# A change to a kernel

A Trainium2 kernel in raw Bass. Each change is traced through the code before it is run; then its result is given, and at the end why.

## The inputs

From the reference program:

~~~python
D_MODEL = 1024
BATCH = 1
SEQ = 4096
DEPTH = 1
N_META = 16
N_Q_HEADS = 8
N_KV_HEADS = 2
HEAD_DIM = 64
Q_GROUP = N_Q_HEADS // N_KV_HEADS
ATTN_DIM = N_Q_HEADS * HEAD_DIM
KV_DIM = N_KV_HEADS * HEAD_DIM
WINDOW = 128
BLK = 128
PAD = BLK - N_META
N_BUCKETS = 32
MAX_DISTANCE = 128
CONV_CH = D_MODEL // 2
CONV_W = 3
IN_PROJ = ATTN_DIM + 2 * KV_DIM + 3 * CONV_CH
MIX_DIM = ATTN_DIM + CONV_CH
SPLITS = (ATTN_DIM, ATTN_DIM + KV_DIM, ATTN_DIM + 2 * KV_DIM,
          ATTN_DIM + 2 * KV_DIM + CONV_CH, ATTN_DIM + 2 * KV_DIM + 2 * CONV_CH)
N_GROUPS = 4
EXPERTS_PER_GROUP = 8
N_EXPERTS = N_GROUPS * EXPERTS_PER_GROUP
TOP_K = 2
D_EXPERT = D_MODEL // 2
MOE_BLK = 128
EPS = 1e-6
NEG_INF = -1e30
kernel_name = 'hymba_swa_sink_shortconv_hier_moe'
_drawn_inputs = setup_inputs
def setup_inputs(seed: int = 0) -> dict:
    key = jax.random.key(seed)
    ks = jax.random.split(key, 20)
    f32 = jnp.float32
    def nrm(k, shape, scale):
        return jax.random.normal(k, shape, f32) * scale
    def gain(k, shape):
        return 1.0 + 0.02 * jax.random.normal(k, shape, f32)
    return {
        'x': nrm(ks[0], (BATCH, SEQ, D_MODEL), 1.0),
        'meta_tokens': nrm(ks[1], (N_META, D_MODEL), 1.0),
        'rel_bias': nrm(ks[2], (N_BUCKETS, N_Q_HEADS), 0.2),
        'mix_norm_g': gain(ks[3], (DEPTH, D_MODEL)),
        'w_in': nrm(ks[4], (DEPTH, D_MODEL, IN_PROJ), D_MODEL ** -0.5),
        'q_norm_g': gain(ks[5], (DEPTH, HEAD_DIM)),
        'k_norm_g': gain(ks[6], (DEPTH, HEAD_DIM)),
        'attn_sinks': nrm(ks[7], (DEPTH, N_Q_HEADS), 0.5),
        'conv_w': nrm(ks[8], (DEPTH, CONV_W, CONV_CH), CONV_W ** -0.5),
        'attn_out_norm_g': gain(ks[9], (DEPTH, ATTN_DIM)),
        'conv_out_norm_g': gain(ks[10], (DEPTH, CONV_CH)),
        'w_out': nrm(ks[11], (DEPTH, MIX_DIM, D_MODEL), MIX_DIM ** -0.5),
        'ffn_norm_g': gain(ks[12], (DEPTH, D_MODEL)),
        'w_group_router': nrm(ks[13], (DEPTH, D_MODEL, N_GROUPS), D_MODEL ** -0.5),
        'b_group_router': nrm(ks[14], (DEPTH, N_GROUPS), 0.01),
        'w_expert_router': nrm(ks[15], (DEPTH, D_MODEL, N_GROUPS, EXPERTS_PER_GROUP), D_MODEL ** -0.5),
        'b_expert_router': nrm(ks[16], (DEPTH, N_GROUPS, EXPERTS_PER_GROUP), 0.01),
        'w_gate': nrm(ks[17], (DEPTH, N_EXPERTS, D_MODEL, D_EXPERT), D_MODEL ** -0.5),
        'w_up': nrm(ks[18], (DEPTH, N_EXPERTS, D_MODEL, D_EXPERT), D_MODEL ** -0.5),
        'w_down': nrm(ks[19], (DEPTH, N_EXPERTS, D_EXPERT, D_MODEL), D_EXPERT ** -0.5),
    }
def setup_inputs(seed=0):
    import zlib
    import numpy as np
    out = dict(_drawn_inputs(seed))
    spreads = {}
    factors = {'q_norm_g': 2.948,
     'k_norm_g': 2.941,
     'attn_sinks': 64.0,
     'attn_out_norm_g': 11.251,
     'conv_out_norm_g': 10.965,
     'b_group_router': 25.205,
     'b_expert_router': 21.337,
     'ffn_norm_g': 6.099}
    for name, (base, spread) in spreads.items():
        noise = np.random.default_rng([zlib.crc32(name.encode()), seed]).standard_normal(out[name].shape)
        drawn = base * np.exp(spread * noise) if base else spread * noise
        out[name] = __import__('jax').numpy.asarray(drawn.astype(out[name].dtype))
    for name, factor in factors.items():
        out[name] = (out[name] * factor).astype(out[name].dtype)
    return out
~~~

## The kernel

This version passes the check below. Parts that the changes do not touch are left out, as marked.

~~~python
import math
from contextlib import ExitStack
import numpy as np
import concourse.bass as bass
from concourse import mybir
ALU = mybir.AluOpType
ACT = mybir.ActivationFunctionType
F32 = mybir.dt.float32
F32R = mybir.dt.float32r
F16 = mybir.dt.float16
BF16 = mybir.dt.bfloat16
I32 = mybir.dt.int32
AX = mybir.AxisListType.X
RMAX = bass.bass_isa.ReduceOp.max
P = 128
# ... lines 16 to 26 left out
GROUPS, PER_GROUP, E = 4, 8, 32
DE = 512
KE = DE // P
# ... lines 30 to 32 left out
XS = 256.0
PS = 2.0 ** 14
# ... lines 35 to 37 left out
def constants():
# ... lines 39 to 42 left out
    c[:, C_W32:C_W32 + E] = np.arange(E, 0, -1)
    c[:, C_SLOT:C_SLOT + E] = np.arange(E) * CAP
# ... lines 45 to 57 left out
class Weights:
    def __init__(self, slots, n, cut):
        self.slots, self.n, self.cut = slots, n, cut
    def raw(self, k, lo=0, hi=None):
        return self.slots[:, k + 1, :].bitcast(F32)[:, lo:self.n if hi is None else hi]
    def cols(self, part):
        return (0, self.cut) if part == 0 else (self.cut, self.n)
    def half(self, which, k, c0, width):
        lo, hi = self.cols(int(c0 >= self.cut))
        at = 2 * lo + which * (hi - lo) + c0 - lo
# ... lines 68 to 70 left out
class Signal:
    def __init__(self, sem, per=1, first=1):
        self.sem, self.per, self.first = sem, per, first
    def at(self, t, part=None):
        part = self.per if part is None else part
        if isinstance(t, int):
            return self.per * (t - self.first) + part
        return t * self.per + (part - self.per * self.first)
def after(eng, signal, t, part=None):
    value = signal.at(t, part)
    if not isinstance(value, int) or value > 0:
        eng.wait_ge(signal.sem, value)
def hold(eng, passed):
    eng.sem_inc(passed, 1)
def build(nc, x, meta_tokens, rel_bias, mix_norm_g, w_in, q_norm_g, k_norm_g, attn_sinks, conv_w,
          attn_out_norm_g, conv_out_norm_g, w_out, ffn_norm_g, w_group_router, b_group_router,
          w_expert_router, b_expert_router, w_gate, w_up, w_down, consts, onehot, out):
    x2 = x.rearrange("b s d -> (b s) d")
    table = nc.dram_tensor("slot_table", [E * CAP, 2], I32).ap()
    hn_dram = nc.dram_tensor("hn_rows", [SEQ + P, D], F32).ap()
    u_dram = nc.dram_tensor("u_rows", [(TILES + 1) * P, CC], F32).ap()
    band_dram = nc.dram_tensor("band_rows", [P, HEADS * BW], F32).ap()
    def bcast(a, n, offset=0):
        return bass.AP(a.tensor, a.offset + offset, [[0, P], [1, n]])
    with ExitStack() as keep:
        def ksb(name, shape, dt):
            return keep.enter_context(nc.sbuf_tensor(name, shape, dt))
        cst = ksb("cst", [P, CW], F32)
        ident = cst[:, C_ID:C_ID + P]
        blocks_of = ksb("blocks_of", [P, 2 * E], I32)
# ... lines 101 to 113 stand in the diff
        rows_of_y = ksb("rows_of_y", [P, 1], I32)
        rt_stat = ksb("rt_stat", [P, 9], F32)
        own = ksb("own", [P, 2, 12], F32)
        with ExitStack() as ctx:
            mix, mixed = mixer(nc, ctx, locals())
        with ExitStack() as ctx:
            serve = experts(nc, ctx, locals())
        with nc.Block() as block:
            @block.sync
            def _(sp):
                mix["sync"](sp)
                serve["sync"](sp)
            @block.tensor
            def _(pe):
                mix["tensor"](pe)
                serve["tensor"](pe)
            @block.scalar
            def _(act):
                mix["scalar"](act)
                serve["scalar"](act)
            @block.gpsimd
            def _(pool):
                mix["gpsimd"](pool)
                serve["gpsimd"](pool)
            @block.vector
            def _(dve):
                mix["vector"](dve)
                serve["vector"](dve)
def mixer(nc, ctx, env):
    (x2, meta_tokens, rel_bias, mix_norm_g, w_in, q_norm_g, k_norm_g, attn_sinks, conv_w,
     attn_out_norm_g, conv_out_norm_g, w_out, ffn_norm_g, w_group_router, b_group_router,
     w_expert_router, b_expert_router, consts, onehot, out, table, hn_dram, u_dram, band_dram, bcast,
     cst, ident, blocks_of, held, wi_all, load_expert, raw, keep, rt_stat) = (env[n] for n in (
         "x2 meta_tokens rel_bias mix_norm_g w_in q_norm_g k_norm_g attn_sinks conv_w attn_out_norm_g "
         "conv_out_norm_g w_out ffn_norm_g w_group_router b_group_router w_expert_router b_expert_router "
         "consts onehot out table hn_dram u_dram band_dram bcast cst ident blocks_of held wi_all load_expert raw keep rt_stat").split())
    psA, psB, psC, psD, psE, psF, psG, psH = (env[f"ps{c}"] for c in "ABCDEFGH")
    def sb(name, shape, dt=F32):
        return ctx.enter_context(nc.sbuf_tensor(name, shape, dt))
    def sig(name, per=1, first=1):
        return Signal(keep.enter_context(nc.semaphore(name)), per, first)
    wo_all = sb("wo_all", [P, KD + 1, 2 * D], F16)
    w_in_split, w_out_split = Weights(wi_all, IN, O_C), Weights(wo_all, D, 512)
    RT = GROUPS + E
# ... lines 158 to 198 left out
    lgb, lm, cand = sb("lgb", [P, GROUPS + E]), sb("lm", [P, E]), sb("cand", [P, E])
    oh4, pen4 = sb("oh4", [P, GROUPS]), sb("pen4", [P, GROUPS])
    hot1, hot2, rank = sb("hot1", [P, E]), sb("hot2", [P, E]), sb("rank", [P, E])
    both16 = sb("both16", [P, E], F16)
    running = sb("running", [P, E])
# ... lines 204 to 255 left out
    l1_done, bound, all_bound, scaled, hi_done, lo_done = (
        {n: sig(f"{what}_{n}").sem for n in ("in", "out")} for what in
# ... lines 258 to 270 left out
    last = sig("last").sem
    planned = 17
    LAST = TILES
    def schedule(eng, body):
        for t in range(-2, 3):
            body(t)
        with eng.Fori(3, LAST - 1) as t:
            body(t)
    def live(t, lo, hi=TILES):
        return not isinstance(t, int) or lo <= t <= hi
    def sync(sp):
        def load_weights_in():
            for k in range(KD):
                sp.dma_start(w_in_split.raw(k), w_in[0, k * P:(k + 1) * P, :]).then_inc(w_chunk[k], 16)
        def load_weights_out():
            for k in range(KD):
                sp.dma_start(w_out_split.raw(k), w_out[0, k * P:(k + 1) * P, :]).then_inc(w_out_in, 16)
# ... lines 288 to 293 left out
        def load_small():
            sp.dma_start(sinks[:], bcast(attn_sinks, HEADS)).then_inc(small_in, 16)
            sp.dma_start(b_rt[:, 0:GROUPS], bcast(b_group_router, GROUPS)).then_inc(small_in, 16)
            sp.dma_start(b_rt[:, GROUPS:], bcast(b_expert_router, E)).then_inc(small_in, 16)
# ... lines 298 to 318 left out
        def load_x(t):
# ... lines 320 to 322 left out
            else:
                seen(x_hi_s, t - 1)
                seen(x_lo_s, t - 1)
                sp.dma_start(xt[:], x2[bass.ds((t - 1) * P, P), :]).then_inc(x_in.sem, 16)
        def load_residual(t):
# ... lines 328 to 330 left out
            sp.dma_start(xres[:], x2[bass.ds((t - 1) * P, P), :]).then_inc(xres_in.sem, 16)
        def turn_prob(t):
            seen(o_ps, t - 1)
            for g in range(2):
                half = slice(g * D, (g + 1) * D)
                for side, done in enumerate((p_hi, p_lo)):
                    turn(probT_in[g], t, both_probT[:, side, 4 * g:4 * g + 4].rearrange("p h c q -> p (h c) q"),
                         prob16[:, side, half], (done, t, g + 1))
        def store_h(t):
            seen(h_s, t)
            sp.dma_start(out[bass.ds((t - 1) * P, P), :], h[:]).then_inc(rows_out.sem, 16)
# ... lines 342 to 345 left out
        def store_hn(t):
            seen(hn_s, t)
            sp.dma_start(hn_dram[bass.ds((t - 1) * P, P), :], places(t)[2][:]).then_inc(hn_out.sem, 16)
# ... lines 349 to 361 left out
        def store_u(t):
            seen(u_s, t)
            sp.dma_start(u_dram[bass.ds(t * P, P), :], u[:]).then_inc(u_out.sem, 16)
# ... lines 365 to 367 left out
        def load_shifted(t):
            seen(u_out, t)
            seen(cv, t - 1, 5)
            for back in (1, 2):
                sp.dma_start(um[:, back - 1, :], u_dram[bass.ds(t * P - back, P), :]).then_inc(um_in.sem, 16)
        def body(t):
            first = isinstance(t, int)
# ... lines 375 to 379 left out
            if first and t == -2:
                load_weights_in()
                load_gains()
            if first and t == -1:
                load_weights_out()
                load_small()
            if first and t == 2:
# ... lines 387 to 399 left out
                turn_q(t + 1)
            if proj:
                turn_k(t + 1)
                store_u(t + 1)
            if attn:
                turn_a(t)
            if full:
                load_shifted(t + 1)
        schedule(sp, body)
        t = LAST
        turn_x(t)
        load_residual(t - 2)
        turn_prob(t - 1)
        turn_c(t - 1)
        turn_q(t)
        turn_k(t)
        store_h(t - 2)
        store_hn(t - 2)
        turn_hn(t - 2)
        store_u(t)
        turn_a(t - 1)
        load_shifted(t)
        load_residual(t - 1)
        turn_prob(t)
        turn_c(t)
        store_h(t - 1)
        store_hn(t - 1)
        turn_a(t)
        turn_hn(t - 1)
        store_h(t)
# ... lines 430 to 436 stand in the diff
        def split_mm(ps, left, name, n, fresh=False, chunks=range(KD), opens=0, closes=KD - 1):
            weights, width = splits[name], ps.shape[1]
            for k in chunks:
                if fresh:
                    part = 2 * k + 1 + int(n >= weights.cut)
                    pe.wait_ge(hi_done[name], part)
                    pe.wait_ge(lo_done[name], part)
                for j, (l, r) in enumerate(((0, 0), (0, 1), (1, 0))):
                    m = nc.tensor.matmul(ps, left[:, l, k, :], weights.half(r, k, n, width),
                                         start=(k == opens and j == 0), stop=(k == closes and j == 2))
            return m
        def first_projection():
            for k in range(KD):
                for signal, ps, n in ((pkv, psH[:, 0:256], O_K), (pc, psC[:, :], O_C), (ph, psD[:, :], O_H)):
                    m = split_mm(ps, both_xT, "in", n, True, (k,))
                    if k == KD - 1:
                        m.then_inc(signal.sem, 1)
        pe.wait_ge(hot_in, 32)
        for head in range(HEADS):
            pe.wait_ge(spread, 2 + head // 4)
            nc.tensor.matmul(banks[head][:, 0:BW], rbx[head // 4][0:BUCKETS + 1, head % 4 * P:(head % 4 + 1) * P], hot,
                             start=True, stop=True).then_inc(band_ps, 1)
        pe.wait_ge(cst_in, 16)
        def scores(t):
            after(pe, qT_in, t)
            after(pe, kT_in, t)
            after(pe, k_prev, t)
            after(pe, a_s, t - 1)
            for j, ps in enumerate((psA, psB, psC, psD)):
                first = isinstance(t, int) and t == 1
# ... lines 467 to 470 left out
                for i in range(2):
                    hd = 2 * j + i
                    for half in range(2):
                        m = nc.tensor.matmul(ps[:, i * 256:(i + 1) * 256], qT[:, hd, :],
                                             kT[:, half, hd // 4, :], start=(half == 0), stop=(half == 1 and not first))
                    if first:
# ... lines 477 to 604 left out
    def scalar(act):
        s = nc.scalar
        def rstd(signal, t, ss, ln, r, width, at=0):
            s.activation(ln, ss, ACT.Ln, bias=eps, scale=1.0 / width).then_inc(signal.sem, 1)
            after(act, signal, t, at + 1)
            s.activation(r, ln, ACT.Exp, scale=-0.5).then_inc(signal.sem, 1)
        def halve(signal, t, source, junk, ss, ln, r, rx, width, upper, done):
            s.activation(junk, source, ACT.Square, accum_out=ss).then_inc(signal.sem, 1)
# ... lines 613 to 615 left out
            s.activation(rx, r, ACT.Copy, scale=XS).then_inc(signal.sem, 1)
            after(act, signal, t, 4)
            s.activation(upper, source, ACT.Copy, scale=rx).then_inc(done.sem, 1)
        def bounds(n):
            unread = splits[n].slots[:, 0, 0:splits[n].n].bitcast(BF16)
            for k in range(KD):
# ... lines 622 to 627 left out
                s.activation(unread, splits[n].raw(k), ACT.Abs,
                             accum_out=l1[:, which_of[n], k:k + 1]).then_inc(l1_done[n], 1)
        def split_hi(n, chunks):
            w = splits[n]
            act.wait_ge(scaled[n], 1)
            for k in chunks:
                for part in range(2):
                    lo, hi = w.cols(part)
                    if k:
                        act.wait_ge(lo_done[n], 2 * (k - 1) + part + 1)
                    s.activation(w.half(0, k, lo, hi - lo), w.raw(k, lo, hi), ACT.Copy,
                                 scale=g_of[n][:, k:k + 1]).then_inc(hi_done[n], 1)
                if n == "in":
# ... lines 641 to 643 left out
                    s.activation(w_sq[:, k, :], w.half(0, k, O_V, KV * HD), ACT.Square, scale=2.0 ** -15).then_inc(v_sq, 1)
        s.preload_act_table_set("natural_log_exp_and_others")
        act.wait_ge(cst_in, 16)
        def weigh(t):
            for hd in range(HEADS):
                if hd % 2 == 0:
                    after(act, n_top, t, hd // 2 + 1)
                s.activation(prob[:, hd, :], prob[:, hd, :], ACT.Exp, bias=ntop[:, hd:hd + 1], scale=inv_s,
                             accum_out=psum_[:, hd:hd + 1]).then_inc(p_sb.sem, 1)
                if hd % 4 == 3:
# ... lines 654 to 656 left out
                    s.activation(prob16[:, 0, g * D:(g + 1) * D], prob_flat[:, g * D:(g + 1) * D], ACT.Copy,
                                 scale=PS).then_inc(p_hi.sem, 1)
# ... lines 659 to 672 left out
        def norm_h(t):
# ... lines 674 to 679 left out
            s.activation(upper.bitcast(BF16), h[:], ACT.Square, accum_out=ss_h).then_inc(h_rs.sem, 1)
# ... lines 681 to 683 left out
        def upper_hn(t):
            (upper, _), _, rows = places(t)
            after(act, hn_s, t)
            s.activation(upper, rows[:], ACT.Copy, scale=hn_scale).then_inc(hn_hi_s.sem, 1)
        def norm_q(t):
            after(act, pq, t)
            after(act, q_lo, t - 1)
            s.activation(qsq[:], psG[:, :], ACT.Square, scale=inv_in).then_inc(q_sq.sem, 1)
# ... lines 692 to 694 left out
        def norm_kv(t):
            after(act, pkv, t)
            after(act, k_ss, t - 1)
            s.activation(ksq[:], psH[:, 0:P], ACT.Square, scale=inv_in).then_inc(k_sq.sem, 1)
            if isinstance(t, int) and t == 0:
# ... lines 700 to 702 left out
                s.activation(v_root, v_root, ACT.Exp, scale=0.5).then_inc(v_rooted, 1)
                act.wait_ge(v_scaled, 5)
            after(act, v_cur, t - 1)
            s.activation(vst[:, :, 0, :], psH[:, P:2 * P].rearrange("p (h d) -> p h d", h=KV), ACT.Copy,
                         scale=v_scale).then_inc(v_hi.sem, 1)
# ... lines 708 to 710 left out
        def upper_q(t):
            after(act, q_n, t)
            after(act, qT_in, t - 1)
            s.activation(q16[:, :, 0, :], qn[:].rearrange("p (h d) -> p h d", h=HEADS), ACT.Copy,
                         scale=XS).then_inc(q_hi.sem, 1)
        def upper_k(t):
            after(act, k_n, t)
            after(act, kT_in, t - 1)
            s.activation(k16[:, 0], kn[:].unsqueeze(2).to_broadcast([P, KV, 2, HD]), ACT.Copy).then_inc(k_hi.sem, 1)
        def drain_c(t, turned):
# ... lines 721 to 723 left out
            s.activation(Cs[:], psC[:, :], ACT.Copy, scale=inv_in).then_inc(c_sb.sem, 1)
# ... lines 725 to 733 left out
        def weigh_groups(t):
            after(act, rt1, t, 4)
            s.activation(rs[:, 20:24], lgb[:, 0:GROUPS], ACT.Exp, bias=rs[:, 1:2],
                         accum_out=rs[:, 2:3]).then_inc(rt_e.sem, 1)
            after(act, rt1, t, 18)
            s.activation(rs[:, 12:13], rs[:, 11:12], ACT.Exp).then_inc(rt_e.sem, 1)
        def drain_b(t):
            after(act, pb, t)
            after(act, cv, t - 1)
            s.activation(Bs[:], psG[:, :], ACT.Copy, scale=inv_in).then_inc(b_sb.sem, 1)
# ... lines 744 to 802 left out
    def gpsimd(pool):
# ... lines 804 to 816 left out
        for part in range(2):
            pool.dma_start(table[part * E * CAP // 2:(part + 1) * E * CAP // 2].rearrange("(p r) w -> p (r w)", p=P),
# ... lines 819 to 823 left out
        for place, head, n in band_places:
            pool.dma_start(band_dram[:, head * BW:(head + n) * BW], place[:, 0:n * BW]).then_inc(band_out, 16)
        pool.wait_ge(band_out, 16 * len(band_places))
        pool.dma_start(bias[:], bass.AP(band_dram.tensor, band_dram.offset + P - 1,
# ... lines 828 to 832 left out
        def body(t):
# ... lines 834 to 853 left out
            if count:
                after(pool, rt2, t - 2)
                hold(pool, held)
                for n in range(2):
                    where, what = lists(t - 2)
                    g.indirect_dma_start(table, bass.IndirectOffsetOnAxis(ap=where[:, n:n + 1], axis=0),
                                         what[:, n, :], None, bounds_check=E * CAP - 1).then_inc(listed.sem, 16)
# ... lines 861 to 876 left out
    def vector(dve):
# ... lines 878 to 886 left out
        set_up(v.tensor_copy(running[:], cst[:, C_SLOT:C_SLOT + E]))
# ... lines 888 to 896 left out
        for place, head, n in band_places:
            for j in range(n):
                dve.wait_ge(band_ps, head + j + 1)
                v.tensor_copy(place[:, j * BW:(j + 1) * BW], banks[head + j][:, 0:BW]).then_inc(band_sb, 1)
# ... lines 901 to 929 left out
        def scales_of_router():
# ... lines 931 to 933 left out
            for n, (values, width) in enumerate(((flat, KD * RT), (g_ffn[:], D))):
# ... lines 935 to 953 left out
        def scale_of(n):
            c = which_of[n]
            mine, inverse, power = (scale_w[:, q + c:q + c + 1] for q in (0, 4, 6))
# ... lines 957 to 963 left out
            set_up(v.tensor_scalar(power.bitcast(I32), sI[:, 2 + c:3 + c], -1.0, float(268 << 23), ALU.mult, ALU.add))
            set_up(v.tensor_scalar(inverse.bitcast(I32), sI[:, 2 + c:3 + c], float(-(22 << 23)), None, ALU.add))
            v.tensor_scalar(g_of[n][:], g_of[n][:], power, None, ALU.mult).then_inc(scaled[n], 1)
            dve.wait_ge(scaled[n], 1)
        def split_lo(n, chunks):
            w = splits[n]
            for k in chunks:
                for part in range(2):
                    lo, hi = w.cols(part)
                    dve.wait_ge(hi_done[n], 2 * k + part + 1)
                    v.scalar_tensor_tensor(w.half(1, k, lo, hi - lo), w.raw(k, lo, hi), g_of[n][:, k:k + 1],
                                           w.half(0, k, lo, hi - lo), ALU.mult, ALU.subtract).then_inc(lo_done[n], 1)
        def top_scores(t):
# ... lines 977 to 982 left out
            for j, ps in enumerate((psA, psB, psC, psD)):
# ... lines 984 to 1037 left out
        def add_residual(t):
# ... lines 1039 to 1044 left out
            for n, ps in enumerate((psE, psF)):
# ... lines 1046 to 1063 left out
        def lower_hn(t):
            (upper, lower), _, rows = places(t)
# ... lines 1066 to 1100 left out
        def attended(t, turned):
# ... lines 1102 to 1106 left out
            for kv, ps in enumerate((psA, psB)):
# ... lines 1108 to 1124 left out
        def choose_experts(t):
# ... lines 1126 to 1130 left out
            w4, w32 = cst[:, C_W4:C_W4 + GROUPS], cst[:, C_W32:C_W32 + E]
# ... lines 1132 to 1252 left out
        def step(ins):
            steps[0] += 1
            ins.then_inc(last, 1)
            dve.wait_ge(last, steps[0])
        nb, ping, pong = hot1, hot2, rank
        counts = slice(0, E)
        step(v.tensor_tensor(nb[:], running[:], cst[:, C_SLOT:C_SLOT + E], ALU.subtract))
        step(v.tensor_scalar(blocks_of[:, counts], nb[:], float(P - 1), None, ALU.add))
        step(v.tensor_scalar(blocks_of[:, E:], blocks_of[:, counts], 7, None, ALU.arith_shift_right))
        step(v.tensor_scalar(blocks_of[:, counts], blocks_of[:, E:], 2, None, ALU.max))
# ... lines 1263 to 1265 left out
        while shift < E:
            step(v.tensor_copy(pong[:, 0:shift], ping[:, 0:shift]))
            step(v.tensor_tensor(pong[:, shift:], ping[:, shift:], ping[:, 0:E - shift], ALU.add))
            ping, pong = pong, ping
            shift *= 2
        step(v.tensor_tensor(blocks_of[:, E:], ping[:], nb[:], ALU.subtract))
        assert steps[0] == planned
    def mixed(eng):
        eng.wait_ge(cnt_ps.sem, cnt_ps.at(TILES))
        eng.wait_ge(rt_e.sem, rt_e.at(TILES))
        eng.wait_ge(last, planned)
# ... lines 1277 to 1280 left out
def experts(nc, ctx, env):
    out, table, hn_dram, cst, ident, blocks_of, held, raw, raw_in, load_expert, keep, mixed = (env[n] for n in (
        "out table hn_dram cst ident blocks_of held raw raw_in load_expert keep mixed").split())
    slots, slots_old, rows_of_y, rt_stat, own, wi_flat = (env[n] for n in (
        "slots", "slots_old", "rows_of_y", "rt_stat", "own", "wi_flat"))
    psA, psB, psC, psD, psE, psF, psG = (env[f"ps{c}"] for c in "ABCDEFG")
    def sb(name, shape, dt=F32):
        return ctx.enter_context(nc.sbuf_tensor(name, shape, dt))
    def sem(name):
        return keep.enter_context(nc.semaphore(name))
    SCALED = ("gate", "up")
    hi = {n: [sb(f"{n}_hi_{p}", [P, 8, 512], F16) for p in range(2)] for n in SCALED}
    lo = {n: [sb(f"{n}_lo_{p}", [P, 8, 512], F16) for p in range(2)] for n in SCALED}
    hi["down"], lo["down"] = ([sb(f"down_{w}", [P, 8, 512], F32R)] * 2 for w in ("hi", "lo"))
    xg = sb("xg", [P, D])
    gT_hi, gT_lo = sb("gT_hi", [P, KD, P], F16), sb("gT_lo", [P, KD, P], F16)
    gated, act_rows = sb("gated", [P, DE]), sb("act_rows", [P, DE])
    aT_hi, aT_lo = sb("aT_hi", [P, KE, P], F32R), sb("aT_lo", [P, KE, P], F32R)
    y = sb("y", [P, D])
    CHUNKS = 2
    def chunk(t, c):
        return t[:, c * (8 // CHUNKS):(c + 1) * (8 // CHUNKS), :].rearrange("p k n -> p (k n)")
    hn_scale, inv_hn = rt_stat[:, 4:5], rt_stat[:, 8:9]
    of = {n: c for c, n in enumerate(SCALED)}
    def sums(p, n=None):
        return own[:, p, 0:2] if n is None else own[:, p, of[n]:of[n] + 1]
    def most(p):
        return own[:, p, 2:4]
    def power(p, n=None):
        return own[:, p, 8:10] if n is None else own[:, p, 8 + of[n]:9 + of[n]]
    def inverse(p, n=None):
        return own[:, p, 10:12] if n is None else own[:, p, 10 + of[n]:11 + of[n]]
    hi_s = {n: sem(f"hi_s_{n}") for n in raw}
    lo_s = {n: sem(f"lo_s_{n}") for n in raw}
    summed, most_s, step_s = sem("summed"), sem("most_s"), sem("step_s")
    slots_in, moved, shifted, rows_in = sem("slots_in"), sem("moved"), sem("shifted"), sem("rows_in")
    xgT_ps, xgT_hi, xgT_lo = sem("xgT_ps"), sem("xgT_hi"), sem("xgT_lo")
    gate_ps, up_ps, silu_s, act_s = sem("gate_ps"), sem("up_ps"), sem("silu_s"), sem("act_s")
    aT_ps, aT_hi_s, aT_lo_s, y_ps = sem("aT_ps"), sem("aT_hi_s"), sem("aT_lo_s"), sem("y_ps")
    y_act, y_dve, added, cleared = sem("y_act"), sem("y_dve"), sem("added"), sem("cleared")
# ... lines 1321 to 1348 stand in the diff
            pool.indirect_dma_start(xg[:], None, hn_dram, bass.IndirectOffsetOnAxis(ap=slots[:, 0, 0:1], axis=0),
                                    bounds_check=SEQ + P - 1).then_inc(rows_in, 16)
        def scatter(b):
            pool.wait_ge(y_act, b + 1)
            pool.wait_ge(y_dve, b + 1)
            pool.wait_ge(added, 16 * b)
            hold(pool, held)
            g.tensor_copy(rows_of_y[:], slots[:, 3, 0:1]).then_inc(named, 1)
            pool.wait_ge(named, b + 1)
            hold(pool, held)
            pool.indirect_dma_start(out, bass.IndirectOffsetOnAxis(ap=rows_of_y[:], axis=0), y[:], None,
                                    compute_op=ALU.add, bounds_check=SEQ + P - 1).then_inc(added, 16)
        def shift(b):
            g.tensor_copy(slots_old[:], slots[:, 0:3, :]).then_inc(moved, 1)
            pool.wait_ge(moved, b + 1)
            hold(pool, held)
            g.tensor_copy(slots[:, 1:4, :], slots_old[:]).then_inc(shifted, 1)
            pool.wait_ge(shifted, b + 1)
            hold(pool, held)
        def bound_of(e, p):
# ... lines 1369 to 1375 stand in the diff
                pool.sem_inc(shifted, 1)
            else:
                shift(b)
            pool.dma_start(slots[:, 0, :], table[bass.ds(e * CAP + i * P, P), :]).then_inc(slots_in, 16)
            pool.wait_ge(slots_in, 16 * (b + 1))
            if not (isinstance(b, int) and b == 0):
                pool.wait_ge(xgT_ps, 2 * b)
                hold(pool, held)
            gather()
            if known and b < 2:
                pool.wait_ge(cleared, 3)
                pool.sem_inc(named, 1)
                pool.dma_start(out[SEQ + b:SEQ + b + 1, 0:8], y[0:1, 0:8]).then_inc(added, 16)
            else:
                scatter(b)
            pool.wait_ge(rows_in, 16 * (b + 1))
            hold(pool, held)
            if known and b == 1:
                pool.wait_ge(added, 32)
            if isinstance(i, int) and i == 1 and not last:
                bound_of(e + 1, 1 - p)
        bound_of(0, 0)
        mixed(pool)
        pool.wait_ge(cleared, 2)
        total = walk(pool, block_)
        shift(total)
        pool.wait_ge(xgT_ps, 2 * total)
        hold(pool, held)
        gather()
        scatter(total)
        pool.wait_ge(rows_in, 16 * (total + 1))
        hold(pool, held)
        shift(total + 1)
        scatter(total + 1)
        shift(total + 2)
        scatter(total + 2)
        pool.wait_ge(added, 16 * total + 48)
    def tensor(pe):
        def split_mm(ps, l_k, left, right, r_k):
            for n, k in enumerate(l_k):
                for j, (l, r) in enumerate(((left[0], right[0]), (left[0], right[1]), (left[1], right[0]))):
                    m = nc.tensor.matmul(ps[:, :], l[:, k, :], r[:, r_k[n], :], start=(n == 0 and j == 0),
                                         stop=(n == len(l_k) - 1 and j == 2))
            return m
        def transpose_rows(b):
            pe.wait_ge(rows_in, 16 * (b + 1))
            for h, ps in enumerate((psC, psD)):
                for c in range(4):
                    m = nc.tensor.transpose(ps[:, c * P:(c + 1) * P], xg[:, (4 * h + c) * P:(4 * h + c + 1) * P], ident)
                m.then_inc(xgT_ps, 1)
        def turn_act(b):
            pe.wait_ge(act_s, b)
            for c in range(KE):
                m = nc.tensor.transpose(psE[:, c * P:(c + 1) * P], act_rows[:, c * P:(c + 1) * P], ident)
            m.then_inc(aT_ps, 1)
        def down(b):
            pe.wait_ge(aT_hi_s, b)
            pe.wait_ge(aT_lo_s, b)
            pe.wait_ge(y_act, b + 2)
            pe.wait_ge(y_dve, b + 2)
            for half, ps in enumerate((psF, psG)):
                split_mm(ps, range(KE), (aT_hi, aT_lo), (hi["down"][0], lo["down"][0]),
                         [2 * k + half for k in range(KE)]).then_inc(y_ps, 1)
# ... lines 1439 to 1445 stand in the diff
            pe.wait_ge(xgT_lo, 2 * (b + 1))
            if not static0:
                pe.wait_ge(silu_s, b)
            if first:
                weights("gate", e)
            split_mm(psA, range(KD), (gT_hi, gT_lo), (hi["gate"][p], lo["gate"][p]), list(range(KD))).then_inc(gate_ps, 1)
            if not static0:
                turn_act(b)
            if first:
                weights("up", e)
            split_mm(psB, range(KD), (gT_hi, gT_lo), (hi["up"][p], lo["up"][p]), list(range(KD))).then_inc(up_ps, 1)
            transpose_rows(b + 1)
            if not static0:
                if second:
                    weights("down", e)
                down(b)
        mixed(pe)
        pe.sem_inc(y_ps, 4)
        transpose_rows(0)
        total = walk(pe, block_)
        turn_act(total)
        down(total)
# ... lines 1468 to 1490 stand in the diff
            act.wait_ge(added, 16 * b + 16)
            s.activation(y[:, 0:512], psF[:, :], ACT.Copy, scale=gate_of).then_inc(y_act, 1)
        def silu(b, p):
            act.wait_ge(gate_ps, b + 1)
            if not (isinstance(b, int) and b == 0):
                act.wait_ge(act_s, b)
            s.activation(gated[:], psA[:, :], ACT.Silu, scale=inverse(p, "gate")).then_inc(silu_s, 1)
        def turn(b):
            act.wait_ge(aT_ps, b)
            act.wait_ge(y_ps, 2 * b + 2)
            s.activation(aT_hi[:].rearrange("p k c -> p (k c)"), psE[:, :], ACT.Copy).then_inc(aT_hi_s, 1)
        def turn_x(b):
            if not (isinstance(b, int) and b == 0):
                act.wait_ge(up_ps, b)
            for h, ps in enumerate((psC, psD)):
# ... lines 1506 to 1526 stand in the diff
                split("up", e + 1, 1 - p)
        s.preload_act_table_set("silu_and_others")
        for c, n in enumerate(SCALED):
            sum_up(n, 0, 0, wi_flat[:, 12288 + c * 2048:12288 + (c + 1) * 2048].bitcast(BF16))
        mixed(act)
        act.sem_inc(y_act, 3)
        split("gate", 0, 0)
        turn_x(0)
        split("up", 0, 0)
        total = walk(act, block_)
        copy_y(total)
        turn(total)
        copy_y(total + 1)
    def vector(dve):
        v = nc.vector
        def scales(e, p):
            dve.wait_ge(most_s, e + 1)
            done = [0]
            def step(ins):
                done[0] += 1
                ins.then_inc(step_s, 1)
                dve.wait_ge(step_s, SCALE_STEPS * e + done[0])
                hold(dve, held)
            bits, floor = own[:, p, 4:6].bitcast(I32), own[:, p, 6:8].bitcast(I32)
            step(v.tensor_scalar(bits, most(p).bitcast(I32), 0x7F800000, None, ALU.bitwise_and))
            step(v.tensor_scalar(floor, bits, float(30 << 23), None, ALU.max))
            step(v.tensor_scalar(power(p).bitcast(I32), floor, -1.0, float(268 << 23), ALU.mult, ALU.add))
            step(v.tensor_scalar(inverse(p).bitcast(I32), floor, float(-(14 << 23)), None, ALU.add))
            step(v.tensor_scalar(inverse(p), inverse(p), inv_hn, None, ALU.mult))
            assert done[0] == SCALE_STEPS
        def split(n, e, p):
# ... lines 1558 to 1569 stand in the diff
            dve.wait_ge(shifted, b + 2)
            dve.wait_ge(added, 16 * b + 16)
            v.tensor_scalar(y[:, 512:], psG[:, :], gate_of, None, ALU.mult).then_inc(y_dve, 1)
        def product(b, p):
            dve.wait_ge(up_ps, b + 1)
            dve.wait_ge(silu_s, b + 1)
            if not (isinstance(b, int) and b == 0):
                dve.wait_ge(aT_ps, b)
            hold(dve, held)
            v.scalar_tensor_tensor(act_rows[:], psB[:, :], inverse(p, "up"), gated[:], ALU.mult, ALU.mult).then_inc(act_s, 1)
        def turn(b):
            dve.wait_ge(aT_hi_s, b)
            v.tensor_tensor(aT_lo[:].rearrange("p k c -> p (k c)"), psE[:, :],
                            aT_hi[:].rearrange("p k c -> p (k c)").bitcast(F32), ALU.subtract).then_inc(aT_lo_s, 1)
        def turn_x(b):
            for h, ps in enumerate((psC, psD)):
                dve.wait_ge(xgT_hi, 2 * b + h + 1)
                hold(dve, held)
# ... lines 1588 to 1594 stand in the diff
                copy_y(b)
            if second and not last:
                scales(e + 1, 1 - p)
            if not (known and b == 0):
                turn(b)
            if second and not last:
                split("gate", e + 1, 1 - p)
            product(b, p)
            turn_x(b + 1)
            if first:
                split_down(e)
            if second and not last:
                split("up", e + 1, 1 - p)
        v.memset(slots[:], 0).then_inc(cleared, 1)
        dve.wait_ge(cleared, 1)
        v.tensor_copy(slots[:, :, 0], cst[:, C_JUNK:C_JUNK + 1].to_broadcast([P, 4])).then_inc(cleared, 1)
        scales(0, 0)
        mixed(dve)
        v.memset(y[:], 0.0).then_inc(cleared, 1)
        dve.sem_inc(y_dve, 3)
        split("gate", 0, 0)
        turn_x(0)
        split("up", 0, 0)
        total = walk(dve, block_)
        copy_y(total)
        turn(total)
        copy_y(total + 1)
    return dict(sync=sync, tensor=tensor, scalar=scalar, gpsimd=gpsimd, vector=vector)
_INS = ['x', 'meta_tokens', 'rel_bias', 'mix_norm_g', 'w_in', 'q_norm_g', 'k_norm_g', 'attn_sinks', 'conv_w',
        'attn_out_norm_g', 'conv_out_norm_g', 'w_out', 'ffn_norm_g', 'w_group_router', 'b_group_router',
        'w_expert_router', 'b_expert_router', 'w_gate', 'w_up', 'w_down']
# ... lines 1626 to 1638 left out
~~~

## The check

Each version is built for the chip and then run in the instruction-level simulator with its race detector on. The run must end, and the outputs must be finite and agree with the reference within bounds. A version can fail by a data race, a semaphore race, a deadlock, NaN or inf, wrong values, a read of memory that it has not written, or a refusal by the build. The simulator fills memory that was never written with NaN and refuses most reads of bytes that still belong to an earlier tile.

## Change 1, to the kernel above

~~~diff
--- before.py
+++ after.py
@@ -101,13 +101,13 @@
         held = keep.enter_context(nc.semaphore("held"))
         wi_all = ksb("wi_all", [P, KD + 1, 2 * IN], F16)
         wi_flat = wi_all[:].rearrange("p s c -> p (s c)").bitcast(F32)
-        raw = {n: wi_flat[:, j * 4096:(j + 1) * 4096].rearrange("p (k n) -> p k n", k=8)
-               for j, n in enumerate(("gate", "up", "down"))}
-        raw_in = {n: keep.enter_context(nc.semaphore(f"raw_in_{n}")) for n in raw}
-        def load_expert(sp, n, e):
+        place = [wi_flat[:, j * 4096:(j + 1) * 4096].rearrange("p (k n) -> p k n", k=8) for j in range(5)]
+        raw = {"gate": (place[0], place[3]), "up": (place[1], place[4]), "down": (place[2], place[2])}
+        raw_in = {n: [keep.enter_context(nc.semaphore(f"raw_in_{n}_{p}")) for p in range(1 if n == "down" else 2)] for n in raw}
+        def load_expert(sp, n, e, p):
             w = {"gate": w_gate, "up": w_up, "down": w_down}[n]
-            dst = raw[n] if n != "down" else raw[n].rearrange("p (k a) n -> p k (a n)", k=KE)
-            sp.dma_start(dst, w[0, bass.ds(e, 1)].rearrange("o (k p) n -> p (o k) n", p=P)).then_inc(raw_in[n], 16)
+            dst = raw[n][p] if n != "down" else raw[n][p].rearrange("p (k a) n -> p k (a n)", k=KE)
+            sp.dma_start(dst, w[0, bass.ds(e, 1)].rearrange("o (k p) n -> p (o k) n", p=P)).then_inc(raw_in[n][p % len(raw_in[n])], 16)
         psA, psB, psC, psD, psE, psF, psG, psH = (
             keep.enter_context(nc.psum_tensor(f"ps{c}", [P, 512], F32)) for c in "ABCDEFGH")
         slots, slots_old = ksb("slots", [P, 4, 2], I32), ksb("slots_old", [P, 3, 2], I32)
@@ -430,7 +430,7 @@
         store_hn(t)
         turn_hn(t)
         for n in raw:
-            load_expert(sp, n, 0)
+            load_expert(sp, n, 0, 0)
         seen(rows_out, TILES)
         seen(hn_out, TILES)
     def tensor(pe):
@@ -1321,28 +1321,41 @@
     named = sem("named")
     SCALE_STEPS = 5
     def walk(eng, block):
-        def expert(e, p, last=False):
+        def expert(e, p, r, last=False):
             n = eng.value_load(blocks_of[0:1, bass.ds(e, 1)], min_val=2, max_val=TILES)
             base = eng.value_load(blocks_of[0:1, bass.ds(e + E, 1)], min_val=0, max_val=4 * TILES)
             start = 0 if isinstance(e, int) and e == 0 else base
-            block(e, 0, start, p, last)
-            block(e, 1, start + 1, p, last)
+            block(e, 0, start, p, r, last)
+            block(e, 1, start + 1, p, r, last)
             with eng.If(n > 2):
                 with eng.Fori(2, n) as i:
-                    block(e, i, start + i, p, last)
+                    block(e, i, start + i, p, r, last)
             return base + n
-        expert(0, 0)
+        expert(0, 0, 0)
         with eng.Fori(0, (E - 2) // 2) as pair:
-            expert(pair * 2 + 1, 1)
-            expert(pair * 2 + 2, 0)
-        return expert(E - 1, 1, True)
+            expert(pair * 2 + 1, 1, pair)
+            expert(pair * 2 + 2, 0, pair + 1)
+        return expert(E - 1, 1, (E - 1) // 2, True)
     def sync(sp):
+        def split_up(n, e):
+            sp.wait_ge(hi_s[n], CHUNKS * (e + 1))
+            sp.wait_ge(lo_s[n], CHUNKS * (e + 1))
+        def next_loads(e, p, down=True):
+            for n in SCALED:
+                split_up(n, e)
+                load_expert(sp, n, e + 2, p)
+            if down:
+                split_up("down", e)
+                load_expert(sp, "down", e + 1, p)
+        sp.wait_ge(summed, 2)
+        for n in SCALED:
+            load_expert(sp, n, 1, 1)
         mixed(sp)
-        with sp.Fori(1, E) as e:
-            for n in raw:
-                sp.wait_ge(hi_s[n], CHUNKS * e)
-                sp.wait_ge(lo_s[n], CHUNKS * e)
-                load_expert(sp, n, e)
+        with sp.Fori(0, (E - 2) // 2) as pair:
+            next_loads(pair * 2, 0)
+            next_loads(pair * 2 + 1, 1)
+        split_up("down", E - 2)
+        load_expert(sp, "down", E - 1, 0)
     def gpsimd(pool):
         g = nc.gpsimd
         def gather():
@@ -1369,7 +1382,7 @@
             pool.wait_ge(summed, 2 * (e + 1))
             hold(pool, held)
             pool.partition_all_reduce(most(p), sums(p), P, RMAX).then_inc(most_s, 1)
-        def block_(e, i, b, p, last):
+        def block_(e, i, b, p, r, last):
             known = isinstance(b, int)
             if known and b == 0:
                 pool.sem_inc(moved, 1)
@@ -1439,7 +1452,7 @@
         def weights(n, e):
             pe.wait_ge(hi_s[n], CHUNKS * (e + 1))
             pe.wait_ge(lo_s[n], CHUNKS * (e + 1))
-        def block_(e, i, b, p, last):
+        def block_(e, i, b, p, r, last):
             static0 = isinstance(b, int) and b == 0
             first, second = isinstance(i, int) and i == 0, isinstance(i, int) and i == 1
             pe.wait_ge(xgT_hi, 2 * (b + 1))
@@ -1468,23 +1481,23 @@
     gate_of = slots[:, 3, 1:2].bitcast(F32)
     def scalar(act):
         s = nc.scalar
-        def sum_up(n, e, p, junk):
-            act.wait_ge(raw_in[n], 16 * (e + 1))
-            s.activation(junk, raw[n].rearrange("p k n -> p (k n)"), ACT.Abs, accum_out=sums(p, n)).then_inc(summed, 1)
-        def sum_next(n, e, p, b):
+        def sum_up(n, p, r, junk):
+            act.wait_ge(raw_in[n][p], 16 * (r + 1))
+            s.activation(junk, raw[n][p].rearrange("p k n -> p (k n)"), ACT.Abs, accum_out=sums(p, n)).then_inc(summed, 1)
+        def sum_next(n, p, r, b):
             if not (isinstance(b, int) and b == 0):
                 act.wait_ge({"gate": gate_ps, "up": up_ps}[n], b)
-            sum_up(n, e + 1, 1 - p, hi[n][1 - p][:].rearrange("p k n -> p (k n)").bitcast(BF16))
+            sum_up(n, 1 - p, r + p, hi[n][1 - p][:].rearrange("p k n -> p (k n)").bitcast(BF16))
         def split(n, e, p):
             act.wait_ge(step_s, SCALE_STEPS * (e + 1))
             for c in range(CHUNKS):
-                s.activation(chunk(hi[n][p], c), chunk(raw[n], c), ACT.Copy, scale=power(p, n)).then_inc(hi_s[n], 1)
+                s.activation(chunk(hi[n][p], c), chunk(raw[n][p], c), ACT.Copy, scale=power(p, n)).then_inc(hi_s[n], 1)
         def split_down(e, b):
-            act.wait_ge(raw_in["down"], 16 * (e + 1))
+            act.wait_ge(raw_in["down"][0], 16 * (e + 1))
             if not (isinstance(b, int) and b == 0):
                 act.wait_ge(y_ps, 2 * b + 4)
             for c in range(CHUNKS):
-                s.activation(chunk(hi["down"][0], c), chunk(raw["down"], c), ACT.Copy).then_inc(hi_s["down"], 1)
+                s.activation(chunk(hi["down"][0], c), chunk(raw["down"][0], c), ACT.Copy).then_inc(hi_s["down"], 1)
         def copy_y(b):
             act.wait_ge(y_ps, 2 * b + 1)
             act.wait_ge(shifted, b + 2)
@@ -1506,21 +1519,21 @@
                 act.wait_ge(xgT_ps, 2 * b + h + 1)
                 s.activation(gT_hi[:, 4 * h:4 * h + 4, :].rearrange("p k c -> p (k c)"), ps[:, :],
                              ACT.Copy, scale=hn_scale).then_inc(xgT_hi, 1)
-        def block_(e, i, b, p, last):
+        def block_(e, i, b, p, r, last):
             known = isinstance(b, int)
             first, second = isinstance(i, int) and i == 0, isinstance(i, int) and i == 1
             if not (known and b < 2):
                 copy_y(b)
-            if first and not last:
-                sum_next("gate", e, p, b)
             if not (known and b == 0):
                 turn(b)
             silu(b, p)
             if first and not last:
-                sum_next("up", e, p, b)
+                sum_next("gate", p, r, b)
             if second and not last:
                 split("gate", e + 1, 1 - p)
             turn_x(b + 1)
+            if first and not last:
+                sum_next("up", p, r, b)
             if first:
                 split_down(e, b)
             if second and not last:
@@ -1558,12 +1571,12 @@
             for c in range(CHUNKS):
                 dve.wait_ge(hi_s[n], CHUNKS * e + c + 1)
                 hold(dve, held)
-                v.scalar_tensor_tensor(chunk(lo[n][p], c), chunk(raw[n], c), power(p, n), chunk(hi[n][p], c),
+                v.scalar_tensor_tensor(chunk(lo[n][p], c), chunk(raw[n][p], c), power(p, n), chunk(hi[n][p], c),
                                        ALU.mult, ALU.subtract).then_inc(lo_s[n], 1)
         def split_down(e):
             for c in range(CHUNKS):
                 dve.wait_ge(hi_s["down"], CHUNKS * e + c + 1)
-                v.tensor_tensor(chunk(lo["down"][0], c), chunk(raw["down"], c), chunk(hi["down"][0], c).bitcast(F32),
+                v.tensor_tensor(chunk(lo["down"][0], c), chunk(raw["down"][0], c), chunk(hi["down"][0], c).bitcast(F32),
                                 ALU.subtract).then_inc(lo_s["down"], 1)
         def copy_y(b):
             dve.wait_ge(y_ps, 2 * b + 2)
@@ -1588,7 +1601,7 @@
                 v.scalar_tensor_tensor(gT_lo[:, 4 * h:4 * h + 4, :].rearrange("p k c -> p (k c)"), ps[:, :], hn_scale,
                                        gT_hi[:, 4 * h:4 * h + 4, :].rearrange("p k c -> p (k c)"),
                                        ALU.mult, ALU.subtract).then_inc(xgT_lo, 1)
-        def block_(e, i, b, p, last):
+        def block_(e, i, b, p, r, last):
             known = isinstance(b, int)
             first, second = isinstance(i, int) and i == 0, isinstance(i, int) and i == 1
             if not (known and b < 2):
~~~

### Trace

1. The diff, hunk by hunk.
- `build`: `place` cuts `wi_flat` into five 4096-word pieces. `raw` becomes pairs, `raw_in` becomes lists, and `load_expert` takes `p`.
- Mixer `sync`: `load_expert(sp, n, 0, 0)`.
- `walk`: adds an ordinal `r`.
- Expert `sync`: expert 1's gate and up load before `mixed(sp)`; later gate/up loads run two experts ahead, down one ahead.
- `gpsimd`, `tensor` and `vector` `block_`: signature takes `r`.
- Scalar: `sum_up`/`sum_next` use `raw[n][p]` and `raw_in[n][p]`. The gate sum moves behind `silu`, the up sum behind `turn_x(b + 1)`.
- `split`, `split_down`: new indexing on both engines.

2. Does the fifth piece fit? `IN_PROJ` is 512 + 256 + 1536 = 2304. `wi_all` is 9 x 4608 fp16, or 20736 fp32 words per partition. Place 4 ends at 20480. No SBUF is added. Two semaphores are added (gate and up gain one each); the total cannot be formed from the printed lines, against the 256 the Trainium skill's overview gives.

3. Argument shapes. `walk` calls `block(e, i, start, p, r, last)`, and all four `block_` definitions take six. The unchanged initial call `sum_up(n, 0, 0, ...)` now reads p = 0, r = 0, which selects place 0 or 1 and waits for 16. `raw["down"]` has two entries, so `raw[n][1]` exists, and `p % len(raw_in[n])` is 0 for down. The DMA destinations keep shapes [P, 8, 512], or [P, 4, 1024] for down.

4. Early bytes. The initial junk writes cover 12288..14336 and 14336..16384, exactly place 3. Could expert 1's gate DMA meet them? `sp.wait_ge(summed, 2)` precedes it, and the increments are attached to the two activations. Only those two can supply the 2: the next sum sits in the walk and waits on `raw_in[n][1]`, which these same loads feed. The junk is therefore complete.

5. Place 4 is words 16384..20480, in weight slots 7 and 8 (slot 7 is 16128..18432). Who used them? By the printed lines, slot 7 holds split halves of k = 7, and slot 8 holds `raw(7)`. The raw readers finish before `first_projection` passes `hi_done` and `lo_done`. The last `w_in` matmuls belong to tile LAST, and the sync queue gets here only after `turn_q(t)`, `turn_k(t)`, `store_u(t)`, `turn_a(t)`, `store_h(t)` and `store_hn(t)` for t = LAST. h of LAST consumes attention and convolution, which consume every projection. A k = 0 matmul of a group is no later than the k = 7 one, since the Trainium skill's TensorE page states that matmuls complete in program order.

6. The loads now precede `mixed(sp)`. What is still running then is the tail that `mixed` covers, `cnt_ps`, `rt_e` and `last` among it. The printed tail works in `running`, `hot1`, `hot2`, `rank`, `blocks_of`, allocated apart from `wi_all`. The `places(t)` definition and the router buffers are left out, so aliasing of slot 8 is not excluded by printed lines. Nothing printed puts them there.

7. Ordinals. Expert 0: p = 0, r = 0; `sum_next` calls `sum_up(n, 1, 0)`, waiting `raw_in[n][1] >= 16`, expert 1's load. Pair 0, expert 1: p = 1, r = 0 gives parity 0, r + p = 1, wait 32; experts 0 and 2 have supplied it. Expert 2: p = 0, r = 1, parity 1, wait 32, from experts 1 and 3. Middle, pair 7, expert 15: parity 0, r = 8, wait 144; expert 16 is the ninth even one. Pair 14, expert 30: p = 0, r = 15, parity 1, wait 256; expert 31 is the sixteenth odd one. Expert 31 is `last` and sums nothing.

8. Sync loop. Pair 0: e = 0 loads gate/up 2 and down 1, then e = 1 loads gate/up 3 and down 2. Pair 14: e = 28 loads 30 and down 29, e = 29 loads 31 and down 30. The tail waits for down 30 and loads down 31. Every expert is loaded once, and no index exceeds 31.

9. Can a refill overwrite bytes still read? Refilling place p needs `hi_s[n] >= 2*(e+1)` and `lo_s[n] >= 2*(e+1)`, the ends of both splits of e. The sum over e precedes those through `summed`, `most_s` and `step_s`. Down keeps both split waits. Each refill is also issued after its previous load was consumed, so each `raw_in` semaphore has at most one DMA in flight. The Trainium skill's DMA page warns about two in flight on one semaphore; separate parity semaphores keep gate 1 and gate 2 from sharing one.

10. Does the sync order close a cycle? Its waits go gate e, up e, down e, gate e + 1. Act splits gate e and up e in expert e - 1's second block, down e in expert e's first, gate e + 1 in expert e's second: the same order. Gate e + 1 data, summed in expert e's first block, was requested after gate e - 1 was split. Down e was requested after down e - 1. No load waits for its own consumer.

11. The moved sums. The up sum follows `turn_x(b + 1)`, which needs PE's `transpose_rows(b + 1)`, hence pool's gather in block b + 1. Pool calls `bound_of(e + 1)` at that block's end and waits for `summed`. Is the gather behind that wait? No: `gather()` comes first. Its `scatter(b + 1)` waits `y_act >= b + 2`, supplied by `copy_y(b)` at the head of act's block b (preset 3, so `copy_y(2)` gives 4). The copy waits `shifted >= b + 2`, from `shift(b + 1)` at the head of pool block b + 1. `gather` waits for `xgT_ps >= 2*(b + 1)`, from PE block b - 1. At b = 0, block 1's scatter is the static branch needing only `cleared`. Then `turn_x(b + 1)` runs, both sums arrive, and `bound_of` passes. DVE's `copy_y(b + 1)` waits for pool's block b + 2, which follows `bound_of`; the sums do not need it.

12. Junk of those sums goes to `hi[n][1 - p]`. Its last PE reader is block b - 1. The kept waits `gate_ps >= b` and `up_ps >= b` cover it; the later position only adds time. For b = 0 no expert has used parity 1 and `mixed(act)` stands in front, as it did. The accumulator lands in `sums(1 - p, n)`, whose former reduce was passed through `most_s` before expert e - 1's successor split. Gate junk is overwritten by `split("gate", ...)` only behind `step_s`, which follows both sums.

13. Splits. Act and DVE index `raw[n][p]` with the destination's parity: for expert e + 1 called with 1 - p, the same place as loaded (odd in 3/4, even in 0/1). `power(p, n)` derives from sums of that place, so values agree.

14. Weighing. The riskiest new access is the early DMA into places 3 and 4. Place 3 is closed by `sp.wait_ge(summed, 2)`, place 4 by the completed last tile on the sync queue. The residue is a hidden alias in slot 8 used by the router tail. No printed line leads to a failure; the forecast is a pass.

Verdict before the run: it passes the check (chance of passing: 83 in 100).

### Result

The version passed the check. It also gave the right result on a Trainium2 chip.

## Why change 1 passed

A near version failed with a semaphore race:

~~~text
SemaphoreRace: Activation (I-4438) waits for semaphore $101 raw_in_gate >= 32, which can be met by SP (I-606) (incremented it to 32) and also by SP (I-633) (incremented it to 48): on hardware the wait may pass after either.
~~~

From that version to this one (the hunks that bear on the fault; 5 others are left out):

~~~diff
--- before.py
+++ after.py
@@ -104,9 +104,9 @@
         place = [wi_flat[:, j * 4096:(j + 1) * 4096].rearrange("p (k n) -> p k n", k=8) for j in range(5)]
         raw = {"gate": (place[0], place[3]), "up": (place[1], place[4]), "down": (place[2], place[2])}
-        raw_in = {n: keep.enter_context(nc.semaphore(f"raw_in_{n}")) for n in raw}
+        raw_in = {n: [keep.enter_context(nc.semaphore(f"raw_in_{n}_{p}")) for p in range(1 if n == "down" else 2)] for n in raw}
         def load_expert(sp, n, e, p):
             w = {"gate": w_gate, "up": w_up, "down": w_down}[n]
             dst = raw[n][p] if n != "down" else raw[n][p].rearrange("p (k a) n -> p k (a n)", k=KE)
-            sp.dma_start(dst, w[0, bass.ds(e, 1)].rearrange("o (k p) n -> p (o k) n", p=P)).then_inc(raw_in[n], 16)
+            sp.dma_start(dst, w[0, bass.ds(e, 1)].rearrange("o (k p) n -> p (o k) n", p=P)).then_inc(raw_in[n][p % len(raw_in[n])], 16)
         psA, psB, psC, psD, psE, psF, psG, psH = (
             keep.enter_context(nc.psum_tensor(f"ps{c}", [P, 512], F32)) for c in "ABCDEFGH")
@@ -1322,19 +1322,19 @@
     SCALE_STEPS = 5
     def walk(eng, block):
-        def expert(e, p, last=False):
+        def expert(e, p, r, last=False):
             n = eng.value_load(blocks_of[0:1, bass.ds(e, 1)], min_val=2, max_val=TILES)
             base = eng.value_load(blocks_of[0:1, bass.ds(e + E, 1)], min_val=0, max_val=4 * TILES)
             start = 0 if isinstance(e, int) and e == 0 else base
-            block(e, 0, start, p, last)
-            block(e, 1, start + 1, p, last)
+            block(e, 0, start, p, r, last)
+            block(e, 1, start + 1, p, r, last)
             with eng.If(n > 2):
                 with eng.Fori(2, n) as i:
-                    block(e, i, start + i, p, last)
+                    block(e, i, start + i, p, r, last)
             return base + n
-        expert(0, 0)
+        expert(0, 0, 0)
         with eng.Fori(0, (E - 2) // 2) as pair:
-            expert(pair * 2 + 1, 1)
-            expert(pair * 2 + 2, 0)
-        return expert(E - 1, 1, True)
+            expert(pair * 2 + 1, 1, pair)
+            expert(pair * 2 + 2, 0, pair + 1)
+        return expert(E - 1, 1, (E - 1) // 2, True)
     def sync(sp):
         def split_up(n, e):
@@ -1482,11 +1482,11 @@
     def scalar(act):
         s = nc.scalar
-        def sum_up(n, e, p, junk):
-            act.wait_ge(raw_in[n], 16 * (e + 1))
+        def sum_up(n, p, r, junk):
+            act.wait_ge(raw_in[n][p], 16 * (r + 1))
             s.activation(junk, raw[n][p].rearrange("p k n -> p (k n)"), ACT.Abs, accum_out=sums(p, n)).then_inc(summed, 1)
-        def sum_next(n, e, p, b):
+        def sum_next(n, p, r, b):
             if not (isinstance(b, int) and b == 0):
                 act.wait_ge({"gate": gate_ps, "up": up_ps}[n], b)
-            sum_up(n, e + 1, 1 - p, hi[n][1 - p][:].rearrange("p k n -> p (k n)").bitcast(BF16))
+            sum_up(n, 1 - p, r + p, hi[n][1 - p][:].rearrange("p k n -> p (k n)").bitcast(BF16))
         def split(n, e, p):
             act.wait_ge(step_s, SCALE_STEPS * (e + 1))
@@ -1529,10 +1529,10 @@
             silu(b, p)
             if first and not last:
-                sum_next("gate", e, p, b)
+                sum_next("gate", p, r, b)
             if second and not last:
                 split("gate", e + 1, 1 - p)
             turn_x(b + 1)
             if first and not last:
-                sum_next("up", e, p, b)
+                sum_next("up", p, r, b)
             if first:
                 split_down(e, b)
~~~

The easiest place to break is the completion count of the gate and up loads, because loads now run two experts ahead. In the near version all gate loads shared `raw_in_gate`, and the sum of expert 1 waited for `16 * (e + 1)`, here 32.

The load of expert 2 waits only for the splits of expert 0, `split_up(n, e)`, so nothing held it behind that sum's wait or behind the completion of expert 1's load. The message shows this: I-606 raises the count to 32 and I-633 to 48, likely the gate loads of experts 1 and 2. The rule behind the message is that an increment which the wait did not count must be ordered after the wait or after the increments that the wait counted. The skill's DMA page gives the chip side: a later DMA's early engine increments can fill the count before the earlier data has landed. That version was not run on a chip.

Here `raw_in[n][p % len(raw_in[n])]` gives each parity its own semaphore, and the sum waits `raw_in[n][p], 16 * (r + 1)`. The odd gate semaphore next receives expert 3's load. That load waits for `hi_s` and `lo_s` of gate to reach 4, the splits of expert 1. Those splits need `step_s`, then `most_s`, then `summed`, and so the sum that made the wait. One load per semaphore is in flight. The same splits protect the place being refilled.

The trace in hindsight. Step 9 decided it: a refill waits for both splits of the previous holder of its place, and the parity semaphores keep at most one load in flight on each. Step 7 supplied the matching counts: 16 and 32 at the start, 144 for expert 16, 256 for expert 31.

Steps 5 and 6 rested partly on left-out lines: which projection products the last tile's stores consume, and whether router buffers from `places(t)` lie in slot 8. The pass found no such conflict in the simulator, and the chip run gave the right result; neither prints the lines. The semaphore total left open in step 2 was accepted by the build.

To carry over. When DMA loads on one semaphore are issued further ahead, check that the next load on that semaphore is ordered behind the consumer's wait for the previous one or behind the previous load's completion. If buffers alternate by parity, recount each parity's own ordinal for the first, a middle and the last load.
